# A change to a kernel

A Trainium2 kernel in Tile. Each change is traced through the code before it is run; then its result is given, and at the end why.

## The inputs

From the reference program:

~~~python
D_MODEL = 1024
BATCH = 1
SEQ = 1024
DEPTH = 1
D_MIX = D_MODEL
D_A = D_MIX // 2
D_B = D_MIX - D_A
N_HEADS_A = 4
HEAD_DIM_A = D_A // N_HEADS_A
CHUNK = 128
N_GROUPS_B = 4
GROUP_DIM_B = D_B // N_GROUPS_B
D_IN = 3 * D_A + 2 * D_B
EPS = 1e-6
kernel_name = "hybrid_gmlp_fnet_encoder_layer"
_first_inputs = setup_inputs
_narrow_inputs = setup_inputs
_drawn_inputs = setup_inputs
def setup_inputs(seed: int = 0) -> dict:
    key = jax.random.key(seed)
    ks = jax.random.split(key, 16)
    f32 = jnp.float32
    x = jax.random.normal(ks[0], (BATCH, SEQ, D_MODEL), f32)
    pre_g = 1.0 + 0.02 * jax.random.normal(ks[1], (DEPTH, D_MODEL), f32)
    post_g = 1.0 + 0.02 * jax.random.normal(ks[2], (DEPTH, D_MODEL), f32)
    w_in = jax.random.normal(ks[3], (DEPTH, D_MODEL, D_IN), f32) * D_MODEL ** -0.5
    ln_g = 1.0 + 0.02 * jax.random.normal(ks[4], (DEPTH, D_A), f32)
    ln_b = 0.02 * jax.random.normal(ks[5], (DEPTH, D_A), f32)
    w_s = jax.random.normal(ks[6], (DEPTH, N_HEADS_A, CHUNK, CHUNK), f32) * CHUNK ** -0.5
    b_s = 0.02 * jax.random.normal(ks[7], (DEPTH, N_HEADS_A, CHUNK), f32)
    w_f = jax.random.normal(ks[8], (DEPTH, N_GROUPS_B, GROUP_DIM_B, GROUP_DIM_B), f32) * GROUP_DIM_B ** -0.5
    b_f = 0.02 * jax.random.normal(ks[9], (DEPTH, N_GROUPS_B, GROUP_DIM_B), f32)
    w_out = jax.random.normal(ks[10], (DEPTH, D_MIX, D_MODEL), f32) * D_MIX ** -0.5
    return {"x": x, "pre_g": pre_g, "post_g": post_g, "w_in": w_in,
            "ln_g": ln_g, "ln_b": ln_b, "w_s": w_s, "b_s": b_s,
            "w_f": w_f, "b_f": b_f, "w_out": w_out}
def setup_inputs(seed=0):
    import zlib
    import numpy as np
    out = dict(_first_inputs(seed))
    spreads = {}
    factors = {}
    for name, (base, spread) in spreads.items():
        noise = np.random.default_rng([zlib.crc32(name.encode()), seed]).standard_normal(out[name].shape)
        drawn = base * np.exp(spread * noise) if base else spread * noise
        out[name] = __import__('jax').numpy.asarray(drawn.astype(out[name].dtype))
    for name, factor in factors.items():
        out[name] = (out[name] * factor).astype(out[name].dtype)
    return out
def setup_inputs(seed=0):
    out = dict(_narrow_inputs(seed))
    wider = {'post_g': 4.42, 'ln_g': 7.21, 'ln_b': 6.11, 'b_s': 6.78, 'b_f': 4.28}
    for name, times in wider.items():
        mean = out[name].mean()
        out[name] = (mean + times * (out[name] - mean)).astype(out[name].dtype)
    return out
def setup_inputs(seed=0):
    import zlib
    import numpy as np
    out = dict(_drawn_inputs(seed))
    spreads = {}
    factors = {}
    for name, (base, spread) in spreads.items():
        noise = np.random.default_rng([zlib.crc32(name.encode()), seed]).standard_normal(out[name].shape)
        drawn = base * np.exp(spread * noise) if base else spread * noise
        out[name] = __import__('jax').numpy.asarray(drawn.astype(out[name].dtype))
    for name, factor in factors.items():
        out[name] = (out[name] * factor).astype(out[name].dtype)
    return out
~~~

## The kernel

This version passes the check below.

~~~python
from contextlib import ExitStack
import concourse.bass as bass
import concourse.tile as tile
from concourse import mybir
from concourse.masks import make_identity
from concourse._compat import with_exitstack
F32 = mybir.dt.float32
F32R = mybir.dt.float32r
AF = mybir.ActivationFunctionType
ALU = mybir.AluOpType
PE = mybir.EngineType.PE
P = 128
S = 1024
D = 1024
KT = D // P
EPS = 1e-6
WARM = 8
RSQRT2 = 0.7071067811865476
@with_exitstack
def encoder_layer_kernel(
    ctx: ExitStack,
    tc: tile.TileContext,
    x0: bass.AP,
    xT: bass.AP,
    x: bass.AP,
    w_nat: bass.AP,
    w_fea: bass.AP,
    w_out: bass.AP,
    w_sT: bass.AP,
    w_f: bass.AP,
    b_s: bass.AP,
    post_g: bass.AP,
    dft: bass.AP,
    out: bass.AP,
):
    nc = tc.nc
    big = ctx.enter_context(tc.tile_pool(name="big", bufs=1))
    con = ctx.enter_context(tc.tile_pool(name="con", bufs=1))
    sm = ctx.enter_context(tc.tile_pool(name="sm", bufs=4))
    ps = ctx.enter_context(tc.tile_pool(name="ps", bufs=8, space=bass.MemoryType.PSUM))
    NS = 35
    def slot(name, shape=(P, 1024), dt=F32):
        return big.tile(list(shape), dt, tag="S", name=name, bufs=NS)
    def tmp(name, shape=(P, 1024), dt=F32):
        return big.tile(list(shape), dt, tag="tmp", name=name, bufs=6)
    def raw_slot(name):
        return big.tile([P, 1024], F32, tag="raw", name=name, bufs=4)
    def bank(name):
        return ps.tile([P, 512], F32, tag="ps", name=name)
    def split(src, hi, lo, hi_on_act=True):
        if hi_on_act:
            nc.scalar.copy(hi, src)
        else:
            nc.vector.tensor_copy(hi, src)
        nc.vector.tensor_tensor(lo, src, hi.bitcast(F32), op=ALU.subtract)
    def mm3(o, lh, ll, rh, rl, start, stop):
        nc.tensor.matmul(o, lh, rh, start=start, stop=False)
        nc.tensor.matmul(o, lh, rl, start=False, stop=False)
        nc.tensor.matmul(o, ll, rh, start=False, stop=stop)
    head = big.tile([P, 20 + S], F32, tag="raw", name="head", bufs=4)
    wv0 = raw_slot("wv0")
    nc.sync.dma_start(head[:, 0:276], x0[:, 0:276])
    nc.sync.dma_start(wv0[:, 0:512], w_nat[1, 0])
    nc.sync.dma_start(head[:, 276:1044], x0[:, 276:1044])
    vec_sb = con.tile([P, 20], F32, name="vec_sb")
    nc.vector.tensor_copy(vec_sb, head[:, 0:20])
    pre_g, ln_g, b_f, ln_b = (vec_sb[:, a:b] for a, b in ((0, 8), (8, 12), (12, 16), (16, 20)))
    ones = con.tile([P, P], F32, name="ones")
    nc.vector.memset(ones, 1.0)
    ones_r = con.tile([P, P], F32R, name="ones_r")
    nc.scalar.copy(ones_r, ones)
    expo = con.tile([P, 8], F32, name="expo")
    nc.gpsimd.memset(expo, -0.5)
    eps = con.tile([P, 1], F32, name="eps")
    nc.gpsimd.memset(eps, EPS)
    ident = con.tile([P, P], F32, name="ident")
    make_identity(nc, ident)
    def rsqrt(dst, src):
        nc.gpsimd.tensor_tensor(dst, src, expo[:, 0:src.shape[1]], op=ALU.pow)
    pe_order = tc.manual_schedule(engines={PE})
    ctx.enter_context(pe_order)
    warm = bank("warm")
    for i in range(WARM):
        nc.tensor.matmul(warm[:, 0:P], ones, ones, start=True, stop=True)
    halves = [slice(0, 512), slice(512, 1024)]
    hh, hl, wv = [], [], []
    sq = tmp("sq")
    xs = {}
    def square(kt):
        if kt == 0:
            nc.scalar.activation(sq, xs[kt], AF.Square)
        else:
            sq1 = tmp(f"sq{kt}")
            nc.scalar.activation(sq1, xs[kt], AF.Square)
            nc.vector.tensor_tensor(sq, sq, sq1, op=ALU.add)
    for kt in range(KT):
        if kt == 0:
            xr, pg = head[:, 20:1044], head[:, 0:1]
        else:
            xr = raw_slot(f"xr{kt}")
            nc.sync.dma_start(xr, xT[kt - 1])
            pg = pre_g[:, kt:kt + 1]
        if kt % 2 == 0:
            wr = wv0 if kt == 0 else raw_slot(f"wv{kt}")
            wv.append((slot(f"wvh{kt}", (P, 2, 512), F32R), slot(f"wvl{kt}", (P, 2, 512), F32R)))
        wrv = wr.rearrange("p (k n) -> p k n", k=2)[:, kt % 2]
        wh, wl = (t[:, kt % 2] for t in wv[-1])
        if kt > 0:
            nc.sync.dma_start(wrv, w_nat[1, kt])
        h = slot(f"hh{kt}", dt=F32R)
        l = slot(f"hl{kt}", dt=F32R)
        hh.append(h)
        hl.append(l)
        if kt == 0:
            split(wrv, wh, wl, hi_on_act=False)
        for sl in ([slice(0, 256), slice(256, 640), slice(640, 1024)] if kt == 0 else [slice(0, 1024)]):
            nc.scalar.activation(h[:, sl], xr[:, sl], AF.Copy, scale=pg)
            nc.vector.scalar_tensor_tensor(l[:, sl], xr[:, sl], pg, h[:, sl].bitcast(F32), op0=ALU.mult, op1=ALU.subtract)
        if kt > 0:
            split(wrv, wh, wl)
        if kt > 0:
            square(kt - 1)
        xs[kt] = xr
    square(KT - 1)
    sqh = tmp("sqh", dt=F32R)
    sql = tmp("sql", dt=F32R)
    split(sq, sqh, sql)
    def chunk(t, c):
        return t[:, c * P:(c + 1) * P]
    def row_sum(o, hi, lo, sl):
        nc.tensor.matmul(o, ones_r, hi[:, sl], start=True, stop=False)
        nc.tensor.matmul(o, ones_r, lo[:, sl], start=False, stop=True)
    rcol = con.tile([P, 8], F32, name="rcol")
    msq = con.tile([P, 8], F32, name="msq")
    R = con.tile([P, S], F32, name="R")
    Rq = [sm.tile([P, 512], F32, tag="t", name=f"Rq{i}", bufs=4) for i in range(2)]
    def stat_rows(i):
        prow = bank(f"prow{i}")
        row_sum(prow, sqh, sql, halves[i])
        nc.scalar.copy(Rq[i], prow)
    def diagonal(o, t, scale):
        nc.vector.scalar_tensor_tensor(sm.tile([P, P], F32, name="junk", bufs=2), t, scale, ident, op0=ALU.mult, op1=ALU.mult, accum_out=o)
    def stat_finish():
        for i in range(8):
            diagonal(msq[:, i:i + 1], chunk(Rq[i // 4], i % 4), 1.0 / D)
        nc.vector.tensor_scalar_add(msq, msq, EPS)
        rsqrt(rcol, msq)
    def rstd_row():
        for i, sl in enumerate(halves):
            r = R[:, sl]
            nc.scalar.activation(r, Rq[i], AF.Sqrt, bias=eps, scale=1.0 / D)
            nc.vector.reciprocal(r, r)
            t = sm.tile([P, 512], F32, tag="t", name=f"newton{i}", bufs=4)
            nc.vector.tensor_tensor(t, r, r, op=ALU.mult)
            nc.vector.scalar_tensor_tensor(t, Rq[i], D * EPS, t, op0=ALU.add, op1=ALU.mult)
            nc.vector.tensor_scalar(t, t, -0.5 / D, 1.5, op0=ALU.mult, op1=ALU.add)
            nc.vector.tensor_tensor(r, r, t, op=ALU.mult)
    v = []
    def v_finish(c, pv):
        if c % 2 == 0:
            v.append(slot(f"v{c}", (P, 2, 512)))
        vt = v[-1][:, c % 2]
        nc.scalar.activation(vt, pv, AF.Gelu, scale=rcol[:, c:c + 1])
        st = sm.tile([P, 6], F32, name="st")
        nc.vector.bn_stats(st, vt)
        mv = sm.tile([P, 2], F32, name="mv")
        nc.vector.bn_aggr(mv, st)
        ve = sm.tile([P, 1], F32, name="ve")
        nc.vector.tensor_scalar_add(ve, mv[:, 1:2], EPS)
        rs = sm.tile([P, 1], F32, name="rs")
        rsqrt(rs, ve)
        nc.vector.tensor_scalar(vt, vt, mv[:, 0:1], rs, op0=ALU.subtract, op1=ALU.mult)
    def v_step(pv, c, kt):
        wh, wl = (t[:, kt % 2] for t in wv[kt // 2])
        mm3(pv, chunk(hh[kt], c), chunk(hl[kt], c), wh, wl, kt == 0, kt == KT - 1)
    wz = []
    acc = con.tile([P, 260], F32, name="acc")
    h512 = con.tile([P, KT], F32, name="h512")
    def wz_load(i):
        wr = raw_slot(f"wz{i}")
        wrv = wr.rearrange("p (k n) -> p k n", k=2)
        nc.sync.dma_start(wrv, w_nat[0, 2 * i:2 * i + 2].rearrange("k p n -> p k n"))
        fw = tmp(f"fw{i}", (P, 2, 512))
        w4 = wrv.rearrange("p k (g c) -> p k g c", g=4)
        e4 = fw[:, :, 0:260].rearrange("p k (g c) -> p k g c", g=4)
        o4 = fw[:, :, 260:512].rearrange("p k (g c) -> p k g c", g=4)
        a, b = w4[:, :, :, 1:64], w4[:, :, :, 127:64:-1]
        nc.vector.tensor_tensor(e4[:, :, :, 1:64], a, b, op=ALU.add)
        nc.vector.tensor_tensor(o4, a, b, op=ALU.subtract)
        nc.vector.tensor_copy(e4[:, :, :, 0:65:64], w4[:, :, :, 0:65:64])
        for k in range(2):
            kt = 2 * i + k
            h5 = h512[:, kt:kt + 1]
            nc.vector.tensor_tensor(h5, hh[kt].bitcast(F32)[:, 512:513], hl[kt].bitcast(F32)[:, 512:513], op=ALU.add)
            if kt == 0:
                nc.vector.tensor_scalar_mul(acc, fw[:, k, 0:260], h5)
            else:
                nc.vector.scalar_tensor_tensor(acc, fw[:, k, 0:260], h5, acc, op0=ALU.mult, op1=ALU.add)
        t = slot(f"wzh{i}", (P, 2, 512), F32R), slot(f"wzl{i}", (P, 2, 512), F32R)
        split(fw, *t)
        wz.append(t)
    ws_sb = con.tile([P, 512], F32, name="ws_sb")
    Tb = con.tile([P, 512], F32, name="Tb")
    cs_sb = con.tile([P, 129], F32, name="cs_sb")
    wf_sb = con.tile([P, 512], F32, name="wf_sb")
    def const_load():
        nc.sync.dma_start(ws_sb, w_sT)
        nc.sync.dma_start(Tb, b_s.broadcast_to([P, 512]))
        nc.sync.dma_start(cs_sb, dft[:, 780:909])
        nc.sync.dma_start(wf_sb, w_f)
    def feature_load(f):
        wr = raw_slot(f"wf{f}r")
        nc.sync.dma_start(wr, w_fea[f])
        wh = slot(f"wf{f}h", dt=F32R)
        wl = slot(f"wf{f}l", dt=F32R)
        split(wr, wh, wl)
        return wh, wl
    pvs = [bank(f"pv{c}") for c in range(7)]
    for cs in (range(2), range(2, 5), range(5, 7)):
        for term in range(3):
            for c in cs:
                nc.tensor.matmul(pvs[c], chunk((hl if term == 2 else hh)[0], c), wv[0][term == 1][:, 0], start=term == 0, stop=False)
    for kt in range(1, KT):
        for c in range(7):
            v_step(pvs[c], c, kt)
            if kt == KT - 1:
                v_finish(c, pvs[c])
            if (kt, c) in ((5, 6), (6, 2)):
                stat_rows(kt - 5)
        if kt == 6:
            stat_finish()
            rstd_row()
            wq = [feature_load(0)]
            wz_load(0)
            const_load()
            wz_load(1)
    pv = bank("pv7")
    for kt in range(KT):
        v_step(pv, 7, kt)
    v_finish(7, pv)
    pz = []
    folds = {}
    def z_fold(kt):
        hs = tmp(f"hs{kt}")
        nc.vector.tensor_tensor(hs, hh[kt].bitcast(F32), hl[kt].bitcast(F32), op=ALU.add)
        nc.vector.tensor_tensor(hs, hs, R, op=ALU.mult)
        sd = tmp(f"sd{kt}", (P, 2, 4, P))
        hv = hs.rearrange("p (b a) -> p a b", a=8)
        for i, op in enumerate((ALU.add, ALU.subtract)):
            nc.vector.tensor_tensor(sd[:, i, 1:4], hv[:, 1:4], hv[:, 7:4:-1, ::-1], op=op)
            nc.vector.tensor_tensor(sd[:, i, 0, 1:P], hs[:, 4:512:4], hs[:, 1020:512:-4], op=op)
            nc.vector.tensor_copy(sd[:, i, 0, 0:1], hs[:, 0:1])
        folds[kt] = tmp(f"fh{kt}", (P, 2, 4, P), F32R), tmp(f"fl{kt}", (P, 2, 4, P), F32R)
        split(sd, *folds[kt])
    def z_step(kt):
        if kt == 0:
            pz.extend(bank(f"pz{t}") for t in range(4))
        fh, fl = folds[kt]
        wh, wl = (t[:, kt % 2] for t in wz[kt // 2])
        for t in range(4):
            for i, cs in enumerate((slice(0, 260), slice(260, 512))):
                for j, (l, r) in enumerate(((fh, wh), (fh, wl), (fl, wh))):
                    nc.tensor.matmul(pz[t][:, cs], l[:, i, t], r[:, cs], start=kt == 0 and i == 0 and j == 0, stop=kt == KT - 1 and i == 1 and j == 2, skip_group_check=True)
    z = []
    def z_evac():
        nc.vector.tensor_scalar_mul(acc, acc, R[:, 512:513])
        for t in range(4):
            if t % 2 == 0:
                z.append(slot(f"z{t}", (P, 2, 4, P)))
            zt = z[-1][:, t % 2]
            nc.scalar.copy(zt[:, :, 0:65], pz[t][:, 0:260].rearrange("p (g c) -> p g c", g=4))
            nc.scalar.copy(zt[:, :, 65:P], pz[t][:, 260:512].rearrange("p (g c) -> p g c", g=4))
    Z = []
    def dft_group(g):
        H = tmp(f"H{g}", (P, 10, 65))
        T = tmp(f"T{g}", (P, 10, 65))
        Zm = tmp(f"Zm{g}", (P, 8, 65))
        pa, pb = bank(f"pa{g}"), bank(f"pb{g}")
        def mm(o, lhsT, c0, c1, first, last):
            nc.tensor.matmul(o, lhsT, dft_sb[:, c0:c1], start=first, stop=last, skip_group_check=True)
        mm(pa[:, 0:260], z[0][:, 0, g], 0, 260, True, False)
        mm(pa[0:65, 0:260].rearrange("p (m r k) -> p m r k", m=2, r=2)[:, :, 0], acc[:, g * 65:g * 65 + 65], 650, 780, False, False)
        mm(pa[:, 260:390], z[1][:, 0, g], 390, 520, False, True)
        mm(pb[:, 0:130], z[0][:, 1, g], 260, 390, True, False)
        mm(pb[:, 130:260], z[1][:, 1, g], 520, 650, False, True)
        nc.scalar.copy(H[:, 0:6], pa[:, 0:390].rearrange("p (a k) -> p a k", a=6))
        nc.scalar.copy(H[:, 6:10], pb[:, 0:260].rearrange("p (a k) -> p a k", a=4))
        def tt(o, a, b, op):
            nc.vector.tensor_tensor(o, a, b, op=op)
        def stt(o, n, c, e):
            nc.vector.scalar_tensor_tensor(o, n, c, e, op0=ALU.mult, op1=ALU.add)
        tt(T[:, 0:2], H[:, 6:8], H[:, 8:10], ALU.add)
        tt(T[:, 2:4], H[:, 6:8], H[:, 8:10], ALU.subtract)
        h, t, q = H[64:P], T[64:P], Zm[64:P]
        tt(t[:, 4:6], h[:, 1:4:2], h[:, 5:3:-1], ALU.add)
        tt(t[:, 6:8], h[:, 1:4:2], h[:, 5:3:-1], ALU.subtract)
        tt(t[:, 8], t[:, 3], t[:, 0], ALU.add)
        tt(t[:, 9], t[:, 3], t[:, 0], ALU.subtract)
        tt(q[:, 0:7:6], t[:, 4:8:2], t[:, 1:3], ALU.add)
        tt(q[:, 4:1:-2], t[:, 4:8:2], t[:, 1:3], ALU.subtract)
        stt(q[:, 7:0:-6], t[:, 8:10], RSQRT2, t[:, 5:8:2])
        stt(q[:, 3:6:2], t[:, 8:10], -RSQRT2, t[:, 5:8:2])
        h, t, q = H[0:65], T[0:65], Zm[0:65]
        tt(t[:, 4:6], h[:, 0:3:2], h[:, 4:6], ALU.add)
        tt(t[:, 6:8], h[:, 0:3:2], h[:, 4:6], ALU.subtract)
        tt(t[:, 8], t[:, 1], t[:, 2], ALU.add)
        tt(t[:, 9], t[:, 1], t[:, 2], ALU.subtract)
        tt(q[:, 0:3:2], t[:, 4:8:2], t[:, 0:4:3], ALU.add)
        tt(q[:, 4:7:2], t[:, 4:8:2], t[:, 0:4:3], ALU.subtract)
        stt(q[:, 1:4:2], t[:, 8:10], RSQRT2, t[:, 5:8:2])
        stt(q[:, 5:8:2], t[:, 8:10], -RSQRT2, t[:, 5:8:2])
        zs = slot(f"Z{g}", (P, 2, 8, 65), F32R)
        split(Zm, zs[:, 0], zs[:, 1])
        Z.append(zs)
    cw = {}
    def channel_split():
        wfs = slot("wfs", (P, 2, 512), F32R)
        css = slot("css", (P, 2, P), F32R)
        split(wf_sb, wfs[:, 0], wfs[:, 1])
        split(cs_sb[:, 0:P], css[:, 0], css[:, 1])
        cw["w"], cw["c"] = wfs, css
    def channel_dft():
        ch = slot("cwh", (P, 2, 512), F32R)
        cl = slot("cwl", (P, 2, 512), F32R)
        pc = bank("pc")
        mm3(pc, cw["c"][:, 0], cw["c"][:, 1], cw["w"][:, 0], cw["w"][:, 1], True, True)
        split(pc, ch[:, 0], cl[:, 0])
        for t in (ch, cl):
            nc.vector.tensor_scalar_mul(t[:, 1], t[:, 0].bitcast(F32), cs_sb[:, 128:129])
        cw["m"] = ch, cl
    def gate_bias():
        pt = bank("pt")
        row_sum(pt, wss[:, 0], wss[:, 1], slice(0, 512))
        for hd in range(4):
            sl = slice(hd * P, (hd + 1) * P)
            nc.vector.scalar_tensor_tensor(Tb[:, sl], pt[:, sl], ln_b[:, hd:hd + 1], Tb[:, sl], op0=ALU.mult, op1=ALU.add)
    wss = slot("wss", (P, 2, 512), F32R)
    split(ws_sb, wss[:, 0], wss[:, 1])
    wz_load(2)
    wq.append(feature_load(1))
    wz_load(3)
    def feature_tile(f, epilogue, between=None):
        wh, wl = wq[f]
        for half, sl in enumerate(halves):
            pf = bank(f"pf{f}{half}")
            for kt in range(KT):
                ks = slice(kt * P, (kt + 1) * P)
                mm3(pf, wh[:, ks], wl[:, ks], hh[kt][:, sl], hl[kt][:, sl], kt == 0, kt == KT - 1)
            if between and half == 0:
                between()
            epilogue(half, sl, pf)
            after(2 * f + half)
        if f + 2 < 12:
            wq.append(feature_load(f + 2))
    Bf = []
    def fourier_group(g):
        Bg = tmp(f"B{g}", (P, 8, P))
        Bf.append(Bg)
        gs = slice(g * P, (g + 1) * P)
        ch, cl = cw["m"]
        for half in range(2):
            ks = slice(half * 4, half * 4 + 4)
            po = [bank(f"po{g}{half}{i}") for i in range(2)]
            for i in range(2):
                mm3(po[i][:, 0:260], ch[:, i, gs], cl[:, i, gs], Z[g][:, 0, ks], Z[g][:, 1, ks], True, True)
            p0, p1 = (p[:, 0:260].rearrange("p (k n) -> p k n", k=4) for p in po)
            nc.scalar.activation(Bg[:, ks, 0:65], p0, AF.Identity, bias=b_f[:, g:g + 1])
            lo = 4 - half * 4
            rev = Bg[:, lo:lo + 4, 127:64:-1][:, ::-1, :]
            nc.vector.tensor_scalar_add(rev, p1[:, :, 1:64], b_f[:, g:g + 1])
    A = {}
    def gate_head(hd, first):
        if first:
            gate_bias()
        A[hd] = slot(f"A{hd}")
        hs = slice(hd * P, (hd + 1) * P)
        tb = Tb[:, hs].unsqueeze(1).broadcast_to([P, 4, P])
        for half, sl in enumerate(halves):
            pg = bank(f"pg{hd}{half}")
            for i in range(4):
                c = half * 4 + i
                nc.tensor.matmul(pg[:, i * P:(i + 1) * P], v[c // 2][:, c % 2, hs], ws_sb[:, hs], start=i == 0, stop=i == 3, skip_group_check=True)
            nc.vector.scalar_tensor_tensor(A[hd][:, sl].rearrange("p (c n) -> p c n", c=4), pg.rearrange("p (c n) -> p c n", c=4), ln_g[:, hd:hd + 1], tb, op0=ALU.mult, op1=ALU.add)
    mh, ml = [], []
    def scaled(pf, sl, func):
        t = sm.tile([P, 512], F32, tag="t", name="t", bufs=4)
        nc.vector.tensor_tensor(t, pf, R[:, sl], op=ALU.mult)
        nc.scalar.activation(t, t, func)
        return t
    def u_epilogue(f):
        def run(half, sl, pf):
            t = scaled(pf, sl, AF.Gelu)
            nc.vector.tensor_tensor(A[f][:, sl], A[f][:, sl], t, op=ALU.mult)
        return run
    def g_epilogue(f, src):
        m0 = slot(f"mh{f}", dt=F32R)
        m1 = slot(f"ml{f}", dt=F32R)
        mh.append(m0)
        ml.append(m1)
        def run(half, sl, pf):
            t = scaled(pf, sl, AF.Silu)
            nc.vector.tensor_tensor(t, t, src[:, sl], op=ALU.mult)
            split(t, m0[:, sl], m1[:, sl])
        return run
    z_at = {2: 0, 3: 1, 5: 2, 6: 3, 8: 4, 9: 5, 11: 6, 12: 7}
    dft_sb = slot("dft_sb", (P, 780))
    def after(i):
        if i in z_at:
            z_step(z_at[i])
            if z_at[i] < 6:
                z_fold(z_at[i] + 2)
        if i == 9:
            channel_split()
        if i == 12:
            channel_dft()
            z_evac()
        if 13 <= i <= 16:
            dft_group(i - 13)
        if 14 <= i <= 17:
            fourier_group(i - 14)
    nc.sync.dma_start(dft_sb, dft[:, 0:780])
    for kt in range(2):
        z_fold(kt)
    for f in range(4):
        feature_tile(f, u_epilogue(f), lambda: gate_head(f, f == 0))
    for f in range(4, 8):
        feature_tile(f, g_epilogue(f - 4, A[f - 4]))
    woh, wol = [[], []], [[], []]
    def out_load(half, i):
        wr = raw_slot(f"wo{half}{i}")
        wrv = wr.rearrange("p (k n) -> p k n", k=2)
        nc.sync.dma_start(wrv, w_out[2 * i:2 * i + 2, :, half * 512:(half + 1) * 512].rearrange("k p n -> p k n"))
        wh = slot(f"wo{half}{i}h", (P, 2, 512), F32R)
        wl = slot(f"wo{half}{i}l", (P, 2, 512), F32R)
        split(wrv, wh, wl)
        woh[half].append(wh)
        wol[half].append(wl)
    for f in range(8, 12):
        feature_tile(f, g_epilogue(f - 4, Bf[f - 8].rearrange("p k n -> p (k n)")))
        out_load(0, f - 8)
    for i in range(4):
        out_load(1, i)
    pg_sb = tmp("pg_sb")
    nc.sync.dma_start(pg_sb, post_g.broadcast_to([P, D]))
    nc.vector.tensor_scalar_mul(pg_sb, pg_sb, float(D) ** 0.5)
    x_t = x.rearrange("(c p) d -> c p d", c=8)
    out_t = out.rearrange("(c p) d -> c p d", c=8)
    xin, yt, ssq = {}, {}, {}
    def x_load(i):
        xin[i] = raw_slot(f"x{i}")
        nc.sync.dma_start(xin[i], x_t[i])
    def y_part(i, j, lo, hi):
        w = hi - lo
        half, a = lo // 512, lo % 512
        py = bank(f"py{i}{j}")[:, 0:w]
        ss = slice(i * P, (i + 1) * P)
        for e in range(8):
            mm3(py, mh[e][:, ss], ml[e][:, ss], woh[half][e // 2][:, e % 2, a:a + w], wol[half][e // 2][:, e % 2, a:a + w], e == 0, e == 7)
        if j == 0:
            ssq[i] = sm.tile([P, 4], F32, name="ssq")
            yt[i] = tmp(f"y{i}")
        jk = sm.tile([P, 512], F32, tag="t", name="jk", bufs=4)
        nc.scalar.activation(jk[:, 0:w], py, AF.Square, accum_out=ssq[i][:, j:j + 1])
        return py
    def y_scale(i, py, lo, hi):
        nc.vector.tensor_tensor(yt[i][:, lo:hi], py, pg_sb[:, lo:hi], op=ALU.mult)
    def y_tile(i, parts, outs):
        n = len(parts)
        part = sm.tile([P, 1], F32, name="part")
        rs = sm.tile([P, 1], F32, name="rsy")
        for j, (lo, hi) in enumerate(parts):
            py = y_part(i, j, lo, hi)
            if j < n - 1:
                y_scale(i, py, lo, hi)
                prev = D * EPS if j == 0 else part
                nc.vector.tensor_scalar_add(part, ssq[i][:, j:j + 1], prev)
            yield
        nc.vector.tensor_tensor(part, ssq[i][:, n - 1:n], part, op=ALU.add)
        rsqrt(rs, part)
        y_scale(i, py, lo, hi)
        for lo, hi in outs:
            nc.vector.scalar_tensor_tensor(yt[i][:, lo:hi], yt[i][:, lo:hi], rs, xin[i][:, lo:hi], op0=ALU.mult, op1=ALU.add)
            nc.sync.dma_start(out_t[i][:, lo:hi], yt[i][:, lo:hi])
        yield
    parts = [(0, 512), (512, 1024)]
    for i in range(3):
        x_load(i)
    first = [y_tile(i, parts, [(0, D)]) for i in range(2)]
    for _ in range(3):
        for g in first:
            next(g)
    for i in range(2, 8):
        if i > 2:
            x_load(i)
        last = i == 7
        for _ in y_tile(i, [(0, 512), (512, 768), (768, 1024)] if last else parts, parts if last else [(0, D)]):
            pass
def _dft_consts():
    import numpy as np
    r, k2, c = np.arange(128), np.arange(65), np.arange(128)
    def cis(s):
        a = 2 * np.pi * ((s[:, None] * k2[None, :]) % 1024) / 1024
        return np.stack([np.cos(a), -np.sin(a)], axis=1)
    u = cis(4 * r)
    sign = np.where(r % 2 == 0, 1.0, -1.0)[:, None, None]
    m = [u, sign * u, cis(1 + 8 * r), cis(2 + 8 * r), cis(3 + 8 * r)]
    alt = np.broadcast_to(np.where(k2 % 2 == 0, 1.0, -1.0), (128, 2, 65))
    b = 2 * np.pi * ((c[:, None] * np.where(r <= 64, r, r - 64)[None, :]) % 128) / 128
    n = 1.0 / np.sqrt(1024.0 * 128.0)
    cs = n * np.where(r <= 64, np.cos(b), np.sin(b))
    parts = [t.reshape(128, 130) for t in m + [alt]] + [cs, np.where(r <= 64, 1.0, -1.0)[:, None]]
    return np.concatenate(parts, axis=1).astype(np.float32)
def kernel(**inputs):
    import numpy as np
    import concourse.bacc as _bacc
    from concourse.bass_utils import run_bass_kernel_spmd as _run
    a = {k: np.asarray(v) for k, v in inputs.items()}
    x = a["x"][0]
    w = a["w_in"][0]
    u, v, ga, z, gb = (w[:, i * 512:(i + 1) * 512] for i in range(5))
    fea = np.concatenate([u, ga, gb], axis=1).reshape(8, 128, 12, 128).transpose(2, 1, 0, 3).reshape(12, 128, 1024)
    arrays = {
        "x0": np.concatenate([a["pre_g"].reshape(8, 128).T, a["ln_g"].reshape(4, 128).T, a["b_f"].reshape(4, 128).T, a["ln_b"].reshape(4, 128).T, x.T[0:128]], axis=1),
        "xT": x.T[128:].reshape(7, 128, 1024),
        "x": x,
        "w_nat": np.stack([z.reshape(8, 128, 512), v.reshape(8, 128, 512)]),
        "w_fea": fea,
        "w_out": a["w_out"][0].reshape(8, 128, 1024),
        "w_sT": a["w_s"][0].transpose(2, 0, 1).reshape(128, 512),
        "w_f": a["w_f"][0].transpose(1, 0, 2).reshape(128, 512),
        "b_s": a["b_s"].reshape(1, 512),
        "post_g": a["post_g"].reshape(1, 1024),
        "dft": _dft_consts(),
    }
    arrays = {f"in_{k}": np.ascontiguousarray(v) for k, v in arrays.items()}
    nc = _bacc.Bacc("TRN2", target_bir_lowering=False, num_devices=1)
    args = {k[3:]: nc.dram_tensor(k, v.shape, mybir.dt.from_np(v.dtype), kind="ExternalInput").ap() for k, v in arrays.items()}
    args["out"] = nc.dram_tensor("out_0", (S, D), F32, kind="ExternalOutput").ap()
    with tile.TileContext(nc) as tc:
        encoder_layer_kernel(tc, **args)
    r = _run(nc, [arrays], core_ids=[0])
    return r.results[0]["out_0"].reshape(1, S, D)
~~~

## The check

Each version is built for the chip and then run in the instruction-level simulator with its race detector on. The run must end, and the outputs must be finite and agree with the reference within bounds. A version can fail by a data race, a semaphore race, a deadlock, NaN or inf, wrong values, a read of memory that it has not written, or a refusal by the build. The simulator fills memory that was never written with NaN and refuses most reads of bytes that still belong to an earlier tile. Tile gives a tile its slot at its first write; tiles of one tag take their slots in the order in which the code first writes them, while other ready work may be reordered; a deadlock over slots is found when the kernel is built.

## Change 1, to the kernel above

~~~diff
--- before.py
+++ after.py
@@ -15,6 +15,9 @@
 KT = D // P
 EPS = 1e-6
 WARM = 8
+GATE_AT = (2, 3, 4, 6)
+Z_AT = (3, 5, 6, 7, 9, 10, 12, 13)
+DFT0 = 14
 RSQRT2 = 0.7071067811865476
 @with_exitstack
 def encoder_layer_kernel(
@@ -148,8 +151,7 @@
     def rstd_row():
         for i, sl in enumerate(halves):
             r = R[:, sl]
-            nc.scalar.activation(r, Rq[i], AF.Sqrt, bias=eps, scale=1.0 / D)
-            nc.vector.reciprocal(r, r)
+            nc.scalar.activation(r, Rq[i], AF.Abs_reciprocal_sqrt, bias=eps, scale=1.0 / D)
             t = sm.tile([P, 512], F32, tag="t", name=f"newton{i}", bufs=4)
             nc.vector.tensor_tensor(t, r, r, op=ALU.mult)
             nc.vector.scalar_tensor_tensor(t, Rq[i], D * EPS, t, op0=ALU.add, op1=ALU.mult)
@@ -339,15 +341,13 @@
     wz_load(2)
     wq.append(feature_load(1))
     wz_load(3)
-    def feature_tile(f, epilogue, between=None):
+    def feature_tile(f, epilogue):
         wh, wl = wq[f]
         for half, sl in enumerate(halves):
             pf = bank(f"pf{f}{half}")
             for kt in range(KT):
                 ks = slice(kt * P, (kt + 1) * P)
                 mm3(pf, wh[:, ks], wl[:, ks], hh[kt][:, sl], hl[kt][:, sl], kt == 0, kt == KT - 1)
-            if between and half == 0:
-                between()
             epilogue(half, sl, pf)
             after(2 * f + half)
         if f + 2 < 12:
@@ -368,11 +368,8 @@
             lo = 4 - half * 4
             rev = Bg[:, lo:lo + 4, 127:64:-1][:, ::-1, :]
             nc.vector.tensor_scalar_add(rev, p1[:, :, 1:64], b_f[:, g:g + 1])
-    A = {}
-    def gate_head(hd, first):
-        if first:
-            gate_bias()
-        A[hd] = slot(f"A{hd}")
+    U = []
+    def gate_head(hd):
         hs = slice(hd * P, (hd + 1) * P)
         tb = Tb[:, hs].unsqueeze(1).broadcast_to([P, 4, P])
         for half, sl in enumerate(halves):
@@ -380,17 +377,16 @@
             for i in range(4):
                 c = half * 4 + i
                 nc.tensor.matmul(pg[:, i * P:(i + 1) * P], v[c // 2][:, c % 2, hs], ws_sb[:, hs], start=i == 0, stop=i == 3, skip_group_check=True)
-            nc.vector.scalar_tensor_tensor(A[hd][:, sl].rearrange("p (c n) -> p c n", c=4), pg.rearrange("p (c n) -> p c n", c=4), ln_g[:, hd:hd + 1], tb, op0=ALU.mult, op1=ALU.add)
+            t = sm.tile([P, 512], F32, tag="t", name="gate", bufs=4)
+            nc.vector.scalar_tensor_tensor(t.rearrange("p (c n) -> p c n", c=4), pg.rearrange("p (c n) -> p c n", c=4), ln_g[:, hd:hd + 1], tb, op0=ALU.mult, op1=ALU.add)
+            nc.vector.tensor_tensor(U[hd][:, sl], U[hd][:, sl], t, op=ALU.mult)
     mh, ml = [], []
-    def scaled(pf, sl, func):
-        t = sm.tile([P, 512], F32, tag="t", name="t", bufs=4)
-        nc.vector.tensor_tensor(t, pf, R[:, sl], op=ALU.mult)
-        nc.scalar.activation(t, t, func)
-        return t
     def u_epilogue(f):
+        U.append(slot(f"U{f}"))
         def run(half, sl, pf):
-            t = scaled(pf, sl, AF.Gelu)
-            nc.vector.tensor_tensor(A[f][:, sl], A[f][:, sl], t, op=ALU.mult)
+            t = sm.tile([P, 512], F32, tag="t", name="t", bufs=4)
+            nc.vector.tensor_tensor(t, pf, R[:, sl], op=ALU.mult)
+            nc.scalar.activation(U[f][:, sl], t, AF.Gelu)
         return run
     def g_epilogue(f, src):
         m0 = slot(f"mh{f}", dt=F32R)
@@ -398,33 +394,41 @@
         mh.append(m0)
         ml.append(m1)
         def run(half, sl, pf):
-            t = scaled(pf, sl, AF.Silu)
+            t = sm.tile([P, 512], F32, tag="t", name="t", bufs=4)
+            nc.vector.tensor_tensor(t, pf, R[:, sl], op=ALU.mult)
+            nc.scalar.activation(t, t, AF.Silu)
             nc.vector.tensor_tensor(t, t, src[:, sl], op=ALU.mult)
             split(t, m0[:, sl], m1[:, sl])
         return run
-    z_at = {2: 0, 3: 1, 5: 2, 6: 3, 8: 4, 9: 5, 11: 6, 12: 7}
+    gate_at = GATE_AT
+    z_at = Z_AT
     dft_sb = slot("dft_sb", (P, 780))
     def after(i):
+        if i == 1:
+            gate_bias()
+        if i in gate_at:
+            gate_head(gate_at.index(i))
         if i in z_at:
-            z_step(z_at[i])
-            if z_at[i] < 6:
-                z_fold(z_at[i] + 2)
+            kt = z_at.index(i)
+            z_step(kt)
+            if kt < 6:
+                z_fold(kt + 2)
         if i == 9:
             channel_split()
-        if i == 12:
+        if i == z_at[-1]:
             channel_dft()
             z_evac()
-        if 13 <= i <= 16:
-            dft_group(i - 13)
-        if 14 <= i <= 17:
-            fourier_group(i - 14)
+        if i - DFT0 in range(4):
+            dft_group(i - DFT0)
+        if i - DFT0 - 1 in range(4):
+            fourier_group(i - DFT0 - 1)
     nc.sync.dma_start(dft_sb, dft[:, 0:780])
     for kt in range(2):
         z_fold(kt)
     for f in range(4):
-        feature_tile(f, u_epilogue(f), lambda: gate_head(f, f == 0))
+        feature_tile(f, u_epilogue(f))
     for f in range(4, 8):
-        feature_tile(f, g_epilogue(f - 4, A[f - 4]))
+        feature_tile(f, g_epilogue(f - 4, U[f - 4]))
     woh, wol = [[], []], [[], []]
     def out_load(half, i):
         wr = raw_slot(f"wo{half}{i}")
~~~

### Trace

1. The diff, in order.
 - Constants `GATE_AT`, `Z_AT` and `DFT0` are added. They are schedule positions and touch no memory.
 - `rstd_row`: `Sqrt` plus `reciprocal` becomes one `Abs_reciprocal_sqrt` activation into `R`.
 - `feature_tile` loses `between`, so the gate work moves to `after`.
 - `gate_head`: the `A` slots go. The gate value goes to an `sm` tile of tag "t", then multiplies `U[hd]` in place.
 - `u_epilogue`: a new slot `U{f}` (tag "S"), whose halves are written by the Gelu.
 - `g_epilogue`: `scaled` is inlined and reads `U[f-4]`.
 - `after`: `gate_bias` at 1, gate heads at `GATE_AT`, z steps at `Z_AT`, channel DFT at 13, DFT groups at 14 to 17, Fourier groups at 15 to 18.

2. The activation. `nc.scalar.activation(r, Rq[i], AF.Abs_reciprocal_sqrt, bias=eps, scale=1.0 / D)` reads SBUF and writes SBUF on ScalarE. `eps` is memset on gpsimd at the start, and `Rq[i]` is written by `stat_rows(i)` at kt 5 and 6, before `rstd_row`. The Newton lines follow: `t = r*r`, `(Rq + D*EPS)*t`, then `1.5 - 0.5/D*t`, then `r*t`. A modest seed error shrinks quadratically. The Trainium skill warns of accuracy for `Rsqrt` and `Reciprocal` and does not name this function; whether the builder and simulator accept it is not shown. No certain fault here.

3. `gate_bias` at `after(1)`. It reads `wss` (split before the feature tiles), `ln_b` and `Tb` (DMA in `const_load`), and rewrites `Tb`. The first `gate_head` is at i = 2, after it in code, so `tb` reads the finished bias. Closed.

4. Positions. `after(2 * f + half)` gives i = 0,1 for f = 0; 2,3 for f = 1; 4,5 for f = 2; 6,7 for f = 3. `gate_head(gate_at.index(i))` with `GATE_AT = (2, 3, 4, 6)` gives head 0 at i = 2, head 1 at 3, head 2 at 4, head 3 at 6.

5. Does every head read only written bytes of `U[hd]`? The read is `nc.vector.tensor_tensor(U[hd][:, sl], U[hd][:, sl], t, op=ALU.mult)` inside `for half, sl in enumerate(halves)`, so each call reads columns 0:512 and 512:1024. The writer is `nc.scalar.activation(U[f][:, sl], t, AF.Gelu)`, one half per epilogue.
 - Head 0 at i = 2: `U[0]` halves are written at i = 0 and 1. Good.
 - Head 1 at i = 3: halves are written at i = 2 and 3, and `epilogue(half, sl, pf)` stands before `after`. Good.
 - Head 2 at i = 4: only columns 0:512 of `U[2]` have been written. Columns 512:1024 get their Gelu at i = 5, later in the code. The read comes first.
 - Head 3 at i = 6: the same, with columns 512:1024 written at i = 7.

6. Can Tile's ordering rescue step 5? Dependencies follow program order: the multiply at i = 4 has no earlier writer of `U[2][:, 512:1024]`, and the Gelu at i = 5 is a later write that must wait for it. The multiply of half 1 therefore always reads bytes that no one has written under that name. The Gelu would afterwards overwrite the product, so the gate would also be lost for heads 2 and 3.

7. What lies in those bytes? The count of tag "S" first writes: 24 (`wv`, `hh`, `hl`), `wf0` 26, `wz0` 28, `wz1` 30, four `v` 34, `wss` 35, `wz2` 37, `wf1` 39, `wz3` 41, `dft_sb` 42, `U0` 43, `wf2` 45, `U1` 46, `wf3` 48, `U2` 49. With 35 slots, `U2` reuses an earlier tile's slot. Its upper half still holds that tile's data, which the simulator refuses to have read.

8. Does a slot deadlock at build come before that? Before i = 4 the releases are 8 (`wv`), 1 (`wss`), 2 (`wf0`), 2 (`wf1`) = 13, so 48 tiles fit and `U2` is the 49th. It must wait for `wz0`, whose last reader is `z_step(1)` at i = 5. `v` is held until head 3.
 The PE order up to there is `pf20`, `pg20`, `pg21`, `pf21`, then `z_step(1)`. Banks: four `pz` from i = 3 plus these four make 8. The four "t" tiles (t at 4, two gate tiles, t at 5) fill 4 buffers, and neither the matmuls nor the bank evacuations need `U2`. `z_step(1)` needs `folds[1]`, made before the tiles, and `wz[0]`. So PE reaches it, `wz0` frees two slots and `U2` proceeds. No cycle.

9. Later slots. `wf4` is 51 and `U3` 52, against 35 + 13 + 2 (`wz0`) + 2 (`wf2`) = 52; it fits. Near the end `mh4`, `ml4` are 79 and 80. The releases by i = 15 reach 79, and `Z1` is released by `fourier_group(1)` at i = 16, whose matmuls do not need `ml4`. `Z2` (81) then waits for the `z` tiles and `dft_sb`, released by the `dft_group(3)` matmuls at 17, which do not need `Z2`. No cycle shows.

10. z schedule. `Z_AT` has eight entries: kt 0 at i = 3, kt 7 at i = 13. Each `z_fold(kt + 2)` follows `z_step(kt)`, so folds precede their steps. `channel_split` at 9 precedes `channel_dft` at 13, and `z_evac` at 13 precedes `dft_group(0)` at 14. `fourier_group(0)` at 15 precedes the first use of `Bf[0]` in tile 8 (i = 16). `Bf[3]` arrives at 18, before tile 11 (i = 22). `Bf[f - 8]` is indexed when each tile is built: f = 9 begins after i = 17, when three entries exist. Closed.

11. Weighing. The steps on slots, banks and the z schedule close. The early read of the upper half of `U[2]`, repeated for `U[3]`, holds on every schedule because no earlier write exists. The forecast is a refusal of that read as memory unwritten or belonging to an earlier tile. Wrong values would follow only if the read were let through. A small share stays for a build refusal or a slot deadlock that the counting missed.

Verdict before the run: it reads memory that it has not written, or goes out of bounds (chance of passing: 3 in 100).

### Result

The version read memory that it had not written, or went out of bounds.

~~~text
RuntimeError: Attempt to read data for sbuf tensor U2_854 (id: 167) accessed memory that's potentially conflicting with
  - wf2h_713 (line 46, id: 151)
~~~

## Trying a fix

Steps 5 and 7 found this: `U2_854` is read by head 2 at i = 4, one half early. Its slot is that of `wf2h_713`, freed by `pf21`, not `wz0`'s as step 8 supposed. `GATE_AT` must place head 2 at 5 or later and head 3, which slips alike, at 7 or later.

~~~diff
--- before.py
+++ after.py
@@ -16,5 +16,5 @@
 EPS = 1e-6
 WARM = 8
-GATE_AT = (2, 3, 4, 6)
+GATE_AT = (2, 3, 5, 7)
 Z_AT = (3, 5, 6, 7, 9, 10, 12, 13)
 DFT0 = 14
~~~

Every head now follows both Gelu writes of its `U`. At i = 5, four `pz` banks plus `pf20`, `pf21`, `pg20` and `pg21` make 8, and four "t" tiles fill 4 buffers; `pf21` frees `wf2` without needing `U2`. `v` is released at 7, still before `mh0`. The remaining risks are the accuracy of `Abs_reciprocal_sqrt`, hidden so far, and a miscounted slot; both look small. Chance of passing: 90 in 100.

The patched version passed the check.

The patched version passed: both halves of `U[2]` and `U[3]` are now written before their heads read them, and in the simulator the values stay within bounds with `Abs_reciprocal_sqrt`; it was not run on a chip. The patch cures the fault. Positions 5 and 7 are the earliest at which heads 2 and 3 can run, so no order is added beyond need. The rest of the change stays.

## Why change 1 failed

The rule: an in-place product over a whole tile must stand, in program order, after every write of its factor. Tile orders conflicting accesses as the code writes them, so it makes a later Gelu wait for an earlier multiply and never swaps the two. The bar on reading bytes of an earlier tile is the checker's; the missing writer is in the code.

A chip would be harmed too (not run): by program order the Gelu at i = 5 overwrites the product, so half of head 2, and likewise of head 3, loses its gate. The kernel before the change was protected because `A[hd]` was written whole by the gate and only then multiplied by the half at hand.

The trace in hindsight. Step 5 decided it. Step 8 is false where it says `U2` "must wait for `wz0`, whose last reader is `z_step(1)` at i = 5": by the trace's own PE order, `pf21` comes before `z_step(1)` and is the last reader of `wf2`, so two slots free earlier. Step 9 errs in the same way where it says `Z2` (81) "then waits for the `z` tiles and `dft_sb`": the `pf81` matmuls, the last readers of `wf8`, come before those of `dft_group(3)` in the PE order and free two slots earlier; its finding of no cycle stands. Its counts, 49th write and 13 releases, recount correctly.

The first run reached the read, so the build had found no slot deadlock and had accepted `Abs_reciprocal_sqrt`, the doubt left in step 2. The pass of the patched version settles that seed's accuracy for this check in the simulator. The second fault of step 5, head 3 at i = 6, is gone in the patched version, where head 3 runs at 7.

To carry over. When an in-place consumer of a whole tile is moved into a schedule table, check for each entry that every half it reads has been written at an earlier position, or at the same one where the write stands first in the code, as `epilogue(half, sl, pf)` stands before `after(2 * f + half)`; here head `hd` needs position 2·`hd` + 1 or later.
